# A change to a kernel

A Trainium2 kernel in raw Bass. Each change is traced through the code before it is run; then its result is given, and at the end why.

## The inputs

From the reference program:

~~~python
D_MODEL = 1024
BATCH = 1
SEQ = 512
DEPTH = 2
DEC_BATCH = 8
DEC_SEQ = 4
PAST_LEN = 1024
PAGE_SIZE = 128
M_HEADS = 4
M_HEAD_DIM = D_MODEL // 8
M_WIDTH = M_HEADS * M_HEAD_DIM
CONV_WIDTH = 4
M_CHUNK = 64
A_HEAD_DIM = 64
A_HEADS = (D_MODEL // 2) // A_HEAD_DIM
A_KV_HEADS = A_HEADS // 2
A_GROUP = A_HEADS // A_KV_HEADS
A_WIDTH = A_HEADS * A_HEAD_DIM
A_KV_WIDTH = A_KV_HEADS * A_HEAD_DIM
IDX_HEADS = 8
IDX_DIM = 64
TOPK_MAX = 256
Q_BLOCK = 128
ROPE_THETA = 10000.0
D_FF = ((8 * D_MODEL // 3 + 255) // 256) * 256
NORM_EPS = 1e-6
PROJ_SPLITS = (M_WIDTH, M_WIDTH, M_WIDTH, M_WIDTH, M_HEADS, M_HEADS,
               A_WIDTH, A_KV_WIDTH, A_KV_WIDTH, IDX_HEADS * IDX_DIM, IDX_DIM, IDX_HEADS)
D_IN = sum(PROJ_SPLITS)
MIX_WIDTH = M_WIDTH + A_WIDTH
kernel_name = "hybrid_mlstm_dsa_decoder_step"
_drawn_inputs = setup_inputs
def setup_inputs(seed: int = 0) -> dict:
    key = jax.random.key(seed)
    ks = jax.random.split(key, 24)
    n_pages = PAST_LEN // PAGE_SIZE
    n_used = DEC_BATCH * n_pages
    n_pool = n_used + n_used // 4
    def nrm(k, shape, scale=1.0):
        return scale * jax.random.normal(k, shape, jnp.float32)
    page_table = jax.random.permutation(ks[5], n_pool)[:n_used].reshape(DEC_BATCH, n_pages).astype(jnp.int32)
    b_gate = jnp.concatenate([nrm(ks[13], (DEPTH, M_HEADS), 0.1),
                              3.0 + nrm(ks[14], (DEPTH, M_HEADS), 0.5)], axis=-1)
    return {
        "x_prompt": nrm(ks[0], (BATCH, SEQ, D_MODEL)),
        "x_sample": nrm(ks[1], (DEC_BATCH, DEC_SEQ, D_MODEL)),
        "cache_k": nrm(ks[2], (DEPTH, n_pool, PAGE_SIZE, A_KV_HEADS, A_HEAD_DIM)),
        "cache_v": nrm(ks[3], (DEPTH, n_pool, PAGE_SIZE, A_KV_HEADS, A_HEAD_DIM)),
        "cache_kidx": nrm(ks[4], (DEPTH, n_pool, PAGE_SIZE, IDX_DIM)),
        "page_table": page_table,
        "state_C": nrm(ks[6], (DEPTH, DEC_BATCH, M_HEADS, M_HEAD_DIM, M_HEAD_DIM), 0.1),
        "state_n": nrm(ks[7], (DEPTH, DEC_BATCH, M_HEADS, M_HEAD_DIM), 0.1),
        "state_m": nrm(ks[8], (DEPTH, DEC_BATCH, M_HEADS)),
        "state_conv": nrm(ks[9], (DEPTH, DEC_BATCH, CONV_WIDTH - 1, 2 * M_WIDTH)),
        "g_mix": 1.0 + nrm(ks[10], (DEPTH, D_MODEL), 0.1),
        "w_in": nrm(ks[11], (DEPTH, D_MODEL, D_IN), D_MODEL ** -0.5),
        "conv_w": nrm(ks[12], (DEPTH, CONV_WIDTH, 2 * M_WIDTH), CONV_WIDTH ** -0.5),
        "b_gate": b_gate,
        "g_mout": 1.0 + nrm(ks[15], (DEPTH, M_WIDTH), 0.1),
        "g_q": 1.0 + nrm(ks[16], (DEPTH, A_HEAD_DIM), 0.1),
        "g_k": 1.0 + nrm(ks[17], (DEPTH, A_HEAD_DIM), 0.1),
        "w_out": nrm(ks[18], (DEPTH, MIX_WIDTH, D_MODEL), MIX_WIDTH ** -0.5),
        "g_ffn": 1.0 + nrm(ks[19], (DEPTH, D_MODEL), 0.1),
        "w_gate_up": nrm(ks[20], (DEPTH, D_MODEL, 2 * D_FF), D_MODEL ** -0.5),
        "w_down": nrm(ks[21], (DEPTH, D_FF, D_MODEL), D_FF ** -0.5),
    }
def setup_inputs(seed=0):
    import zlib
    import numpy as np
    out = dict(_drawn_inputs(seed))
    spreads = {}
    factors = {'g_q': 2.869}
    for name, (base, spread) in spreads.items():
        noise = np.random.default_rng([zlib.crc32(name.encode()), seed]).standard_normal(out[name].shape)
        drawn = base * np.exp(spread * noise) if base else spread * noise
        out[name] = __import__('jax').numpy.asarray(drawn.astype(out[name].dtype))
    for name, factor in factors.items():
        out[name] = (out[name] * factor).astype(out[name].dtype)
    return out
~~~

## The kernel

This version passes the check below. Parts that the changes do not touch are left out, as marked.

~~~python
from contextlib import ExitStack
import concourse.bass as bass
from concourse import mybir
F32 = mybir.dt.float32
I32 = mybir.dt.int32
ACT = mybir.ActivationFunctionType
ALU = mybir.AluOpType
AX = mybir.AxisListType
P = 128
D = 1024
KT = D // P
SEQ = 512
DB, DT = 8, 4
NS = DB * DT
T = SEQ + NS
HALF = T // 2
DEPTH = 2
PAGE = 128
PAGES = 8
PAST = PAGE * PAGES
POOL = DB * PAGES * 5 // 4
MH = 4
KVH, QH, IH, HD = 4, 8, 8, 64
DFF = 2816
FT = DFF // P
EPS = 1e-6
NEG = -1e30
GONE = -3e38
KEYS = PAST + NS
TOPK_P, TOPK_S = 128, 256
TILES = [(0, P), (P, P), (2 * P, P), (3 * P, P), (SEQ, NS)]
MQ, MK, MV, MO, MI, AQ, AK, IQ, IK = 0, 512, 1024, 1536, 2048, 2056, 2568, 3080, 3592
D_IN = 3664
SLABS = ([("small", 0, 80)]
# ... lines 35 to 39 left out
OUT0 = CONV0 + 8
FFN0 = OUT0 + 8
DOWN0 = FFN0 + 2 * FT
SLOTS = {"small": 1, "tok": 3, "conv": 4, "out": 4, "ffn": 4, "down": 1}
def slots_before(i):
    return sum(SLOTS[kind] for kind, _, _ in SLABS[:i])
STORES = 2 + DB + 1 + 2
CONST = [("ident", P), ("ones", P), ("cos", 160), ("sin", 160), ("bcm", NS), ("blk", DB), ("rep", 2 * P),
         ("sel", MH * P), ("newpen", NS), ("pen0", P)]
CAT = {}
NCONST = 0
# ... lines 51 to 53 left out
def build(nc, A, O):
    ctx = ExitStack()
    with ctx:
        def sb(name, cols, rows=P, dt=F32):
            return ctx.enter_context(nc.sbuf_tensor(name, [rows, cols], dt))
        layer_semaphores = []
        def sem(name, layer=True):
            s = ctx.enter_context(nc.semaphore(name))
            if layer:
                layer_semaphores.append(s)
            return s
# ... lines 65 to 86 left out
        s_out_free = sem("out_free")
# ... lines 88 to 92 left out
        s_c_new = sem("c_new")
# ... lines 94 to 101 left out
        s_raw_zeroed = sem("raw_zeroed")
        s_conv_silu = sem("conv_silu")
        s_k_scaled = sem("k_scaled")
        s_sd = sem("sd")
        s_sd_masked = sem("sd_masked")
        s_act_chain = sem("act_chain")
        s_conv_z = sem("conv_z")
        s_sq1 = sem("sq1")
        s_sum1 = sem("sum1")
        s_rstd1 = sem("rstd1")
# ... lines 112 to 124 left out
        s_qk_rstd = sem("qk_rstd")
        s_tail_turned = sem("tail_turned")
        s_c0_turned = sem("c0_turned")
        s_cq_done = sem("cq_done")
        s_c0_copied = sem("c0_copied")
        s_s_dt = sem("s_dt")
        s_s_de = sem("s_de")
# ... lines 132 to 149 left out
        s_s_exp = sem("s_exp")
        s_s_pt = sem("s_pt")
        s_s_ptc = sem("s_ptc")
        s_sq2 = sem("sq2")
        s_sum2 = sem("sum2")
        s_rstd2 = sem("rstd2")
        s_xn2_ready = sem("xn2_ready")
        s_up_free = sem("up_free")
        s_gate_silu = sem("gate_silu")
        s_xn_ready = sem("xn_ready")
# ... lines 160 to 162 left out
        s_gate_cols_turned = sem("gate_cols_turned")
        s_gate_cols_ready = sem("gate_cols_ready")
        s_conv_done = sem("conv_done")
        s_ktok_copied = sem("ktok_copied")
        s_ktok_turned = sem("ktok_turned")
        s_sscore_copied = sem("sscore_copied")
        s_s_small = sem("s_small")
        s_cq_copied = sem("cq_copied")
        s_cq_turned = sem("cq_turned")
        s_s_sd = sem("s_sd")
        s_s_num = sem("s_num")
        s_kmask_ready = sem("kmask_ready")
        s_u_sum = sem("u_sum")
        s_s_num_read = sem("s_num_read")
        s_n_sum = sem("n_sum")
        s_negm_bc = sem("negm_bc")
# ... lines 179 to 200 left out
        xn = sb("xn", KT * T)
# ... lines 202 to 204 left out
        cq = sb("cq", KT * T)
# ... lines 206 to 208 left out
        R4 = sb("R4", 4224)
# ... lines 210 to 222 left out
        psum = ctx.enter_context(nc.psum_tensor("psum", [P, 8 * 512], F32))
        def ps(bank, n=1):
            return psum[:, 512 * bank:512 * (bank + n)]
        def const(name, rows=P):
            a, n = CAT[name]
            return con[0:rows, a:a + n]
        ident, ones = const("ident"), const("ones")
        xv = x[:, :].rearrange("p (k t) -> p k t", k=KT)
        xnv = xn[:, :].rearrange("p (k t) -> p k t", k=KT)
        cqv = cq[:, :].rearrange("p (k t) -> p k t", k=KT)
# ... lines 233 to 236 left out
        mv = proj[:, 8720:11300].rearrange("p (t h c) -> p t h c", t=5, h=MH)
# ... lines 238 to 240 left out
        kw = xn[:, 0:2560].rearrange("p (t h d) -> p t h d", t=5, h=MH)
# ... lines 242 to 244 left out
        c0 = qk2[:, :].rearrange("p (b h d) -> p b h d", b=DB, h=MH)
# ... lines 246 to 254 left out
        sd = R4[:, 0:2048].rearrange("p (s t) -> p s t", s=4)
        dtmp = R4[:, 2048:3072].rearrange("p (s t) -> p s t", s=2)
        ct = R4[:, 3072:4096].rearrange("p (s t) -> p s t", s=2)
        kmask = R4[0:NS, 2048:3072]
        wP = small[:, 0:32].rearrange("p (t h) -> p t h", t=4)
        wS = small[:, 32:96].rearrange("p (g c) -> p g c", g=2)
        qiTs = small[0:HD, 96:352].rearrange("p (b c) -> p b c", b=DB)
# ... lines 262 to 269 left out
        cqs, dec_bc = small[:, P:2 * P], small[:, 256:288]
# ... lines 271 to 291 left out
        def page_buffer(early, late, b):
            buf = early if b % 4 < 2 else late
            return buf[:, 2048 * (b % 2):2048 * (b % 2) + 2048].rearrange("p (g c) -> p g c", g=PAGES)
        def k_pages(b):
            return page_buffer(ring[:, 0:4096], cq, b)
        def v_pages(b):
            return page_buffer(ring[:, 4096:8192], R4, b)
        k_in = (s_kpage_in0, s_kpage_in1, s_kpage_in2, s_kpage_in3)
        v_in = (s_vpage_in0, s_vpage_in1, s_vpage_in2, s_vpage_in3)
        def sig(f):
            return R4[:, T * (1 + f % 2):T * (1 + f % 2) + T].rearrange("p (h t) -> p h t", h=2)
        def slab_view(i):
            kind, _, n = SLABS[i]
            base = 4096 * (i % 2)
            nk = FT if kind == "down" else KT
            cols = 512 if kind == "ffn" else n
            return ring[:, base:base + nk * cols].rearrange("p (k n) -> p k n", k=nk)
        def slab_arrived(eng, i):
            pieces = sum(2 if SLABS[j][0] in ("small", "ffn") else 1 for j in range(i % 2, i + 1, 2))
            eng.wait_ge(s_slab_in_even if i % 2 == 0 else s_slab_in_odd, 16 * pieces)
# ... lines 312 to 336 left out
                def page(i):
                    return bass.ds(l * POOL + sp.value_load(pages[0:1, i:i + 1], min_val=0, max_val=POOL - 1), 1)
                def load_index_keys(b):
                    for g in range(PAGES):
                        src = A["cache_kidx"][page(b * PAGES + g), :, :].rearrange("a p d -> p (a d)")
                        sp.dma_start(ki_pages[:, b % 2, g, :], src).then_inc(s_kipage_in0 if b % 2 == 0 else s_kipage_in1, 16)
# ... lines 343 to 379 left out
                def load_pages(b, names):
                    for g in range(PAGES):
                        at = page(b * PAGES + g)
                        for name in names:
                            buf, sem = (k_pages(b), k_in[b % 4]) if name == "cache_k" else (v_pages(b), v_in[b % 4])
                            sp.dma_start(buf[:, g, :], A[name][at, :, :].rearrange("a p d -> p (a d)")).then_inc(sem, 16)
                def load_both(b):
                    load_pages(b, ("cache_k", "cache_v"))
# ... lines 388 to 420 left out
        def pool_layer(block, l):
            @block.gpsimd
            def _(pool):
                pool.memset(mv[:, 0:4, :, P:P + 1], 1.0)
                pool.memset(mv[0:NS, 4, :, P:P + 1], 1.0).then_inc(s_ones_set, 1)
                for j in range(3):
                    pool.wait_ge(s_scored, j + 1)
                    blk = penv[:, j, (j + 1) * P:(j + 2) * P]
                    pool.affine_select(out=blk, in_=blk, compare_op=ALU.is_ge, fill=NEG, base=0,
                                       pattern=[[-1, P]], channel_multiplier=1).then_inc(s_masked, 1)
                pool.wait_ge(s_qk_ready, 1)
                pool.wait_ge(s_sscore, 1)
                for m in range(8):
                    ins = pool.memset(raw[m][:, 0:3], 0.0)
                ins.then_inc(s_raw_zeroed, 1)
                for m in range(MH, 2 * MH):
                    pool.wait_ge(s_conv_silu, m + 1)
                    pool.tensor_scalar(cqv[:, m, :], cqv[:, m, :], P ** -0.5, None, ALU.mult).then_inc(s_k_scaled, 1)
                for n in range(4 * MH):
                    s = n % 4
                    pool.wait_ge(s_sd, n + 1)
                    blk = sd[:, s, P * s:P * s + P]
                    pool.affine_select(out=blk, in_=blk, compare_op=ALU.is_ge, fill=0.0, base=0,
                                       pattern=[[1, P]], channel_multiplier=-1).then_inc(s_sd_masked, 1)
        def act_layer(block, l):
            @block.scalar
            def _(act):
                chain = [0]
                def step(ins):
                    chain[0] += 1
                    ins.then_inc(s_act_chain, 1)
                    act.wait_ge(s_act_chain, chain[0])
                def norm(squares, summed, rstd_ready, out):
                    act.activation(cq[:, :], x[:, :], ACT.Square).then_inc(squares, 1)
                    act.wait_ge(summed, 1)
                    step(act.activation(out, ps(4, 2).rearrange("p (h t) -> p h t", h=2)[:, :, 0:HALF], ACT.Ln,
                                        bias=eps[:, :], scale=1.0 / D))
                    act.activation(out, out, ACT.Exp, scale=-0.5).then_inc(rstd_ready, 1)
                def slot(n):
                    act.wait_ge(s_out_done, n + 1)
                    return ps(2 * (n % 2), 2)
                def token_slab(n, parts):
                    for i in range(3):
                        src = slot(n + i).rearrange("p (t c) -> p t c", t=2)
                        for c, m, dst in parts:
                            if i < 2:
                                ins = act.activation(dst[:, 2 * i:2 * i + 2], like(src[:, :, c:c + m], dst, 1), ACT.Copy)
                            else:
                                ins = act.activation(dst[0:NS, 4], like(src[0:NS, 0, c:c + m], dst, 0), ACT.Copy)
                        ins.then_inc(s_out_free, 1)
                def like(src, dst, free):
                    if len(dst.shape) == 3:
                        return src
                    if free:
                        return src.rearrange("p t (h d) -> p t h d", h=dst.shape[2])
                    return src.rearrange("p (h d) -> p h d", h=dst.shape[2])
                def token_group(n, i, m, dst, func):
                    src = slot(n + i).rearrange("p (t c) -> p t c", t=2)
                    if i < 2:
                        ins = act.activation(dst[:, 2 * i:2 * i + 2], like(src[:, :, 0:m], dst, 1), func)
                    else:
                        ins = act.activation(dst[0:NS, 4], like(src[0:NS, 0, 0:m], dst, 0), func)
                    ins.then_inc(s_out_free, 1)
                def conv_silu(m):
                    act.wait_ge(s_conv_z, m + 1)
                    act.activation(cqv[:, m, :], cqv[:, m, :], ACT.Silu).then_inc(s_conv_silu, 1)
                rstd = R4[:, 0:T].rearrange("p (h t) -> p h t", h=2)
                norm(s_sq1, s_sum1, s_rstd1, rstd)
                src = slot(0)[:, 0:400].rearrange("p (t c) -> p t c", t=5)
                act.activation(g80[:, 0:4, :], src[:, 0:4, :], ACT.Copy)
                act.activation(g80[0:NS, 4, :], src[0:NS, 4, :], ACT.Copy).then_inc(s_out_free, 1)
                token_slab(1, [(0, 512, qi[:, :, 0:8, :])])
                token_slab(4, [(0, 512, qk[:, :, 0:8, :])])
# ... lines 494 to 580 left out
                for h in range(MH):
                    act.wait_ge(s_mix_turned, h + 1)
                    if h == 0:
                        act.wait_ge(s_c_new, MH)
                        act.wait_ge(s_stored, 16 * STORES)
                    act.activation(mixv[:, h, :], ps(2 * (h % 2), 2)[:, 0:T], ACT.Copy).then_inc(s_mix_copied, 1)
# ... lines 587 to 615 left out
                    act.wait_ge(s_s_pt, g + 1)
                    act.activation(s_pt[:, 0:8, :].rearrange("p g c -> p (g c)"), ps(3, 2), ACT.Copy)
                    act.activation(s_pt[0:NS, 8, :], ps(5)[0:NS, 0:P], ACT.Copy).then_inc(s_s_ptc, 1)
                act.wait_ge(s_out_free, OUT0 + KT)
                norm(s_sq2, s_sum2, s_rstd2, rstd)
                for f in range(FT):
                    act.wait_ge(s_out_done, FFN0 + 2 * f + 1)
                    if f == 0:
                        act.wait_ge(s_xn2_ready, 1)
                    if f >= 2:
                        act.wait_ge(s_up_free, f - 1)
                    act.activation(sig(f), ps(0, 2).rearrange("p (h t) -> p h t", h=2)[:, :, 0:HALF], ACT.Silu).then_inc(s_gate_silu, 1)
        def tensor_layer(block, l):
            @block.tensor
            def _(pe):
                def slot(n):
                    if n > FFN0 + 1 and n < DOWN0:
                        pe.wait_ge(s_up_free if n % 2 else s_gate_silu, (n - FFN0) // 2)
                    elif n >= DOWN0:
                        pe.wait_ge(s_out_free, n - 1 - 2 * FT)
                    elif n >= 2:
                        pe.wait_ge(s_out_free, n - 1)
                    return ps(2 * (n % 2), 2)
                def token_tile(i, n, t):
                    if t == 0:
                        slab_arrived(pe, i)
                    w = slab_view(i)
                    out = slot(n + t // 2) if t % 2 == 0 else ps(2 * ((n + t // 2) % 2), 2)
                    c, r = TILES[t]
                    for k in range(KT):
                        mm = pe.matmul(out[0:r, 512 * (t % 2):512 * (t % 2) + 512], xnv[:, k, c:c + r], w[:, k, :],
                                       start=(k == 0), stop=(k == KT - 1))
                    if t in (1, 3, 4):
                        mm.then_inc(s_out_done, 1)
                def token_slab(i, n):
                    for t in range(5):
                        token_tile(i, n, t)
                def feature_tile(i, n, c, src):
                    slab_arrived(pe, i)
                    w = slab_view(i)
                    nk = w.shape[1]
                    out = slot(n)
                    for k in range(nk):
                        for hf in range(2):
                            mm = pe.matmul(out[:, 512 * hf:512 * hf + HALF], w[:, k, c:c + P],
                                           src[:, k, HALF * hf:HALF * hf + HALF], start=(k == 0), stop=(k == nk - 1))
                    mm.then_inc(s_out_done, 1)
                def sum_squares(squares, done):
                    pe.wait_ge(squares, 1)
                    for hf in range(2):
                        for k in range(KT):
                            mm = pe.matmul(ps(4 + hf)[:, 0:HALF], ones, cqv[:, k, HALF * hf:HALF * hf + HALF],
                                           start=(k == 0), stop=(k == KT - 1))
                    mm.then_inc(done, 1)
                pe.wait_ge(s_vec_in, 16 * 5)
                pe.transpose(ps(6)[:, 0:80], vec[0:80, :], ident[0:80, 0:80])
                for m in range(8):
                    mm = pe.transpose(ps(7)[:, 24 * m:24 * m + 24], R4[0:24, 3072 + P * m:3072 + P * m + P], ident[0:24, 0:24])
                mm.then_inc(s_conv_state_turned, 1)
                sum_squares(s_sq1, s_sum1)
                pe.wait_ge(s_xn_ready, 1)
                slab_arrived(pe, 0)
                out = slot(0)
                for t, (c, r) in enumerate(TILES):
                    for k in range(KT):
                        mm = pe.matmul(out[0:r, 80 * t:80 * t + 80], xnv[:, k, c:c + r], slab_view(0)[:, k, :],
                                       start=(k == 0), stop=(k == KT - 1))
                mm.then_inc(s_out_done, 1)
                token_slab(1, 1)
                pe.wait_ge(s_out_free, 1)
                pe.wait_ge(s_rstd1, 1)
                pe.wait_ge(s_vec_copied, 1)
# ... lines 688 to 773 left out
                for g in range(9):
# ... lines 775 to 781 left out
                    if g >= 1:
                        h, b0 = (g - 1) // 2, 4 * ((g - 1) % 2)
                        pe.wait_ge(s_c0_copied, g)
                        for i in range(4):
                            b = b0 + i
                            mm = pe.matmul(ps(6)[:, NS * h + DT * b:NS * h + DT * b + DT], ct[:, (g - 1) % 2, P * i:P * i + P],
                                           cqv[:, h, s0 + DT * b:s0 + DT * b + DT], start=True, stop=True)
                        mm.then_inc(s_cq_done, 1)
                for h in range(MH):
                    q, k = cqv[:, h, s0:T], cqv[:, MH + h, s0:T]
# ... lines 792 to 802 left out
                pe.wait_ge(s_s_sd, 1)
                pe.wait_ge(s_ktok_copied, 5)
                pe.wait_ge(s_ones_set, 1)
                for h in range(MH):
                    mm = pe.matmul(ps(2, 2)[0:NS, 256 * h:256 * h + P + 1], sds[:, h, :], mv[0:NS, 4, h, :], start=True, stop=True)
                mm.then_inc(s_s_num, 1)
                for h in range(MH):
                    pe.wait_ge(s_kmask_ready, h + 1)
                    if h >= 1:
                        pe.wait_ge(s_c_new, h)
                    for hf in range(2):
                        mm = pe.matmul(ps(hf), mv[0:NS, 4, h, 0:P], kmask[:, 512 * hf:512 * hf + 512], start=True, stop=True)
                    mm.then_inc(s_u_sum, 1)
                pe.wait_ge(s_s_num_read, 1)
                pe.matmul(ps(5)[0:DB, :], const("blk", NS), kw[0:NS, 4, :, :].rearrange("p h d -> p (h d)"), start=True, stop=True)\
                  .then_inc(s_n_sum, 1)
                pe.wait_ge(s_c_new, MH)
                pe.wait_ge(s_n_new, 1)
                def mem_score(n):
                    h, s = n // 4, n % 4
                    if s == 0:
                        if h >= 2:
                            pe.wait_ge(s_dtmp_ready, 4 * (h - 1))
                        pe.matmul(ps(h % 2), const("sel", MH)[:, P * h:P * h + P], negM[:, 0:SEQ], start=True, stop=True).then_inc(s_negm_bc, 1)
                    if n >= 2:
                        pe.wait_ge(s_sd, n - 1)
                    pe.matmul(ps(2 + n % 2)[:, 0:SEQ - P * s], cqv[:, MH + h, P * s:P * s + P], cqv[:, h, P * s:SEQ],
                              start=True, stop=True).then_inc(s_mem_s, 1)
                mem_score(0)
                mem_score(1)
# ... lines 833 to 876 left out
                def turn_out(j):
                    pe.wait_ge(s_a_tok, j + 1)
                    if j >= 1:
                        pe.wait_ge(s_a_copied, j)
                    for f in range(4):
                        mm = pe.transpose(ps(6)[:, P * f:P * f + P], atok[:, P * f:P * f + P], ident)
                    mm.then_inc(s_a_turned, 1)
# ... lines 884 to 957 left out
                pe.wait_ge(s_mix_ready, 1)
                for m in range(8):
                    feature_tile(8 + m // 4, OUT0 + m, P * (m % 4), mixv)
                sum_squares(s_sq2, s_sum2)
                pe.wait_ge(s_xn2_ready, 1)
                for f in range(FT):
                    feature_tile(10 + f // 2, FFN0 + 2 * f, P * (f % 2), xnv)
                    feature_tile(10 + f // 2, FFN0 + 2 * f + 1, 2 * P + P * (f % 2), xnv)
# ... lines 966 to 968 left out
        def vector_layer(block, l):
            @block.vector
            def _(dve):
                chain = [0]
                def step(ins):
                    chain[0] += 1
                    ins.then_inc(s_dve_chain, 1)
                    dve.wait_ge(s_dve_chain, chain[0])
                def spread(ap, shape, at):
                    return ap.unsqueeze(at).broadcast_to(shape)
# ... lines 979 to 982 left out
                def apply_norm(rstd, g0, ready):
                    for k in range(KT):
                        ins = dve.scalar_tensor_tensor(out=xnv[:, k, :], in0=xv[:, k, :], scalar=vT[:, g0 + k:g0 + k + 1],
                                                       in1=rstd, op0=ALU.mult, op1=ALU.mult)
                    ins.then_inc(ready, 1)
                rstd = R4[:, 0:T]
                dve.wait_ge(s_rstd1, 1)
                apply_norm(rstd, 32, s_xn_ready)
                dve.wait_ge(s_out_free, 1)
                dve.tensor_copy(qi[:, 0:4, 8, :], g80[:, 0:4, 8:72])
                dve.tensor_copy(qi[0:NS, 4, 8, :], g80[0:NS, 4, 8:72])
# ... lines 994 to 999 left out
                def rope(buf, h0, nh, tmp):
                    for tiles, r in ((slice(0, 4), P), (slice(4, 5), NS)):
# ... lines 1002 to 1013 left out
                        step(dve.tensor_tensor(b, b, as_, ALU.add))
                dve.wait_ge(s_out_free, 4)
                rope(qi, 0, 9, R4)
                dve.tensor_copy(qi[:, 0:4, 9, :], qi[:, 0:4, 8, :]).then_inc(s_qi_roped, 1)
                dve.wait_ge(s_gate_turned, 1)
                dve.wait_ge(s_gate_in, 16 * 4)
                dve.tensor_scalar(gr[:, 0, :], ps(4, 2)[0:MH, 0:T], bgate[:, 0:1], None, ALU.add)
                dve.tensor_scalar(gr[:, 1, :], ps(6, 2)[0:MH, 0:T], bgate[:, 1:2], None, ALU.add).then_inc(s_gate_read, 1)
                dve.wait_ge(s_gate_read, 1)
                dve.wait_ge(s_gate_log, 1)
# ... lines 1024 to 1028 left out
                def seqs(row):
                    return row[:, SEQ:T].rearrange("p (b t) -> p b t", b=DB)
# ... lines 1031 to 1058 left out
                def pick(scores, rows, topk):
                    for _ in range(topk // 8):
                        step(dve.max(m8[0:rows, :], scores))
                        step(dve.match_replace(scores, m8[0:rows, :], scores, GONE))
                    step(dve.tensor_scalar(scores, scores, GONE / 2, NEG, ALU.is_gt, ALU.mult))
# ... lines 1064 to 1086 left out
                dve.tensor_copy(pen_s[:, 0:PAST], ps(4, 2)[0:NS, :])
                dve.tensor_tensor(pen_s[:, PAST:KEYS], ps(7)[0:NS, 0:NS], const("newpen", NS), ALU.add).then_inc(s_sscore_copied, 1)
                dve.wait_ge(s_sscore_copied, 1)
                def pick_sample(rounds):
                    for _ in range(rounds):
                        step(dve.max(m8[0:NS, :], pen_s[:, :]))
                        step(dve.match_replace(pen_s[:, :], m8[0:NS, :], pen_s[:, :], GONE))
                for m in range(8):
                    r_ = raw[m]
                    hist = r_[:, 3 + SEQ:571].rearrange("p (b c) -> p b c", b=DB)
                    step(dve.tensor_copy(hist[:, :, 0:3], convst[:, 24 * m:24 * m + 24].rearrange("p (b j) -> p b j", b=DB)))
                    dve.wait_ge(s_out_free, CONV0 + m + 1)
                    if m == 0:
                        dve.wait_ge(s_raw_zeroed, 1)
# ... lines 1101 to 1114 left out
                def columns(t, rows, q):
                    return acol[0:rows, t, q, :]
                for t, (_, r) in enumerate(TILES):
                    dve.wait_ge(s_ktok_turned, t + 1)
                    if t == 0:
                        dve.wait_ge(s_out_done, OUT0)
                    dve.tensor_tensor(kw[0:r, t, :, :], ps(2 + t % 2)[0:r, :].rearrange("p (h d) -> p h d", h=MH),
                                      columns(t, r, 2).unsqueeze(2).broadcast_to([r, MH, P]), ALU.mult).then_inc(s_ktok_copied, 1)
                dve.wait_ge(s_s_small, 1)
                for h in range(MH):
                    ins = dve.tensor_scalar(sds[:, h, :], ps(4)[0:NS, P + NS * h:P + NS * h + NS], acol[0:NS, 4, 0, h:h + 1], 0.0, ALU.add, ALU.min)
                ins.then_inc(s_s_dt, 1)
                dve.tensor_copy(dec_bc, ps(4)[:, 2 * P:2 * P + NS])
                dve.wait_ge(s_cq_done, 8)
                dve.tensor_copy(cqs, ps(6)[:, 0:P]).then_inc(s_cq_copied, 1)
                dve.wait_ge(s_s_de, 1)
                step(dve.tensor_tensor(sds, sds, ps(4)[0:NS, 0:P].rearrange("p (h t) -> p h t", h=MH), ALU.mult))
                dve.tensor_tensor(sds, sds, const("bcm", NS).unsqueeze(1).broadcast_to([NS, MH, NS]), ALU.mult).then_inc(s_s_sd, 1)
                wi = gcols[0:NS, 60:64]
                nqm = R4[0:NS, 0:NS].rearrange("p (h b) -> p h b", h=MH)
# ... lines 1135 to 1144 left out
                step(dve.tensor_tensor(den[0:NS, 4, :], den[0:NS, 4, :], num_s[:, :, P], ALU.add))
                dve.tensor_tensor(htok[0:NS, 4, :, :], htok[0:NS, 4, :, :], num_s[:, :, 0:P], ALU.add).then_inc(s_s_num_read, 1)
                for h in range(MH):
                    if h >= 1:
                        dve.wait_ge(s_u_sum, h)
                    dve.tensor_tensor(kmask.rearrange("p (b d) -> p b d", b=DB), kw[0:NS, 4, h, :].unsqueeze(1).broadcast_to([NS, DB, P]),
                                      const("blk", NS).unsqueeze(2).broadcast_to([NS, DB, P]), ALU.mult).then_inc(s_kmask_ready, 1)
                    step(dve.tensor_tensor(c0[:, :, h, :], c0[:, :, h, :], dec_bc[:, DB * h:DB * h + DB].unsqueeze(2).broadcast_to([P, DB, P]), ALU.mult))
                    dve.wait_ge(s_u_sum, h + 1)
                    dve.tensor_tensor(c0[:, :, h, :], c0[:, :, h, :], ps(0, 2).rearrange("p (b d) -> p b d", b=DB), ALU.add).then_inc(s_c_new, 1)
                dve.wait_ge(s_n0_in, 16)
                nr = nrow.rearrange("p (h d) -> p h d", h=MH)
                step(dve.tensor_tensor(nr, nr, decT.unsqueeze(2).broadcast_to([DB, MH, P]), ALU.mult))
                dve.wait_ge(s_n_sum, 1)
                dve.tensor_tensor(nr, nr, ps(5)[0:DB, :].rearrange("p (h d) -> p h d", h=MH), ALU.add).then_inc(s_n_new, 1)
                def decays(n):
                    h, s = n // 4, n % 4
                    dve.wait_ge(s_negm_bc, h + 1)
                    if n >= 2:
                        dve.wait_ge(s_sd, n - 1)
                    dve.tensor_scalar(dtmp[:, n % 2, P * s:SEQ], ps(h % 2)[:, P * s:SEQ], acol[:, s, 0, h:h + 1], 0.0,
                                      ALU.add, ALU.min).then_inc(s_dtmp_ready, 1)
                def values(h):
                    dve.wait_ge(s_num, h + 1)
                    out = ps(4 + 2 * (h % 2), 2).rearrange("p (t c) -> p t c", t=4)
                    d, nq = den[:, 0:4, h], out[:, :, P]
                    step(dve.tensor_copy(d, nq))
                    step(dve.scalar_tensor_tensor(out=d, in0=d, scalar=-1.0, in1=nq, op0=ALU.mult, op1=ALU.max))
                    step(dve.tensor_tensor(d, d, acol[:, 0:4, 1, h], ALU.max))
                    step(dve.reciprocal(d, d))
                    dve.tensor_tensor(htok[:, 0:4, h, :], out[:, :, 0:P], d.unsqueeze(2).broadcast_to([P, 4, P]), ALU.mult).then_inc(s_num_read, 1)
                decays(0)
                for n in range(4 * MH):
# ... lines 1178 to 1226 left out
                def copy_out(j):
                    dve.wait_ge(s_a_turned, j + 1)
                    dve.tensor_copy(mixv[:, 4:8, P * j:P * j + P], ps(6).rearrange("p (f t) -> p f t", f=4)).then_inc(s_a_copied, 1)
                for n in range(4 * QH + 1):
# ... lines 1231 to 1245 left out
                    if n >= QH and n % QH == 2 or n == 4 * QH:
# ... lines 1247 to 1252 left out
                        dve.tensor_tensor(atok.rearrange("p (h d) -> p h d", h=QH), ps(4 + j % 2).rearrange("p (h d) -> p h d", h=QH),
                                          a_sum[:, j % 2, :].unsqueeze(2).broadcast_to([P, QH, HD]), ALU.mult).then_inc(s_a_tok, 1)
                        if j >= 1:
                            copy_out(j - 1)
# ... lines 1257 to 1270 left out
                def halves(n):
                    dve.wait_ge(s_out_done, n + 1)
                    return ps(2 * (n % 2), 2).rearrange("p (h t) -> p h t", h=2)[:, :, 0:HALF]
                for m in range(KT):
                    v = xv[:, m, :].rearrange("p (h t) -> p h t", h=2)
                    dve.tensor_tensor(v, v, halves(OUT0 + m), ALU.add).then_inc(s_out_free, 1)
                dve.wait_ge(s_out_free, OUT0 + KT)
                dve.wait_ge(s_rstd2, 1)
                apply_norm(R4[:, 0:T], 40, s_xn2_ready)
                dve.wait_ge(s_xn2_ready, 1)
                for f in range(FT):
                    dve.wait_ge(s_gate_silu, f + 1)
                    dve.tensor_tensor(hid[:, f, :].rearrange("p (h t) -> p h t", h=2), sig(f), halves(FFN0 + 2 * f + 1), ALU.mult).then_inc(s_up_free, 1)
                dve.wait_ge(s_up_free, FT)
                for m in range(KT):
                    v = xv[:, m, :].rearrange("p (h t) -> p h t", h=2)
                    dve.tensor_tensor(v, v, halves(DOWN0 + m), ALU.add).then_inc(s_out_free, 1)
                dve.wait_ge(s_out_free, FFN0 + KT)
        xtok = proj[:, 0:5 * D].rearrange("p (t d) -> p t d", t=5)
        with nc.Block() as block:
            @block.sync
            def _(sp):
                sp.dma_start(con[:, :], A["consts"][:, :]).then_inc(s_const_in, 16)
                sp.dma_start(xtok[:, 0:4, :], A["x_prompt"][0, :, :].rearrange("(t p) d -> p t d", p=P)).then_inc(s_x_in, 16)
                sp.dma_start(xtok[0:NS, 4, :], A["x_sample"][:, :, :].rearrange("b t d -> (b t) d")).then_inc(s_x_in, 16)
                sp.dma_start(pages[:, :], A["page_table"][:, :].rearrange("(a b) g -> a (b g)", a=1)).then_inc(s_x_in, 16)
            @block.tensor
            def _(pe):
                pe.wait_ge(s_const_in, 16)
                pe.wait_ge(s_x_in, 48)
                for k in range(KT):
                    if k >= 4:
                        pe.wait_ge(s_x_copied, k - 3)
                    for t, (c, r) in enumerate(TILES):
                        mm = pe.transpose(ps(2 * (k % 4), 2)[:, c:c + r], xtok[0:r, t, P * k:P * k + P], ident[0:r, 0:r])
                    mm.then_inc(s_x_turned, 1)
            @block.vector
            def _(dve):
                dve.memset(eps[:, :], EPS)
                for k in range(KT):
                    dve.wait_ge(s_x_turned, k + 1)
                    dve.tensor_copy(xv[:, k, :], ps(2 * (k % 4), 2)[:, 0:T]).then_inc(s_x_copied, 1)
                dve.wait_ge(s_x_copied, KT)
        with nc.Fori(0, DEPTH) as l:
            with nc.Block() as layer:
# ... lines 1316 to 1326 left out
            def _(pe):
                for t, (c, r) in enumerate(TILES):
                    if t >= 4:
                        pe.wait_ge(s_y_copied, t - 3)
                    for k in range(KT):
                        mm = pe.transpose(ps(2 * (t % 4), 2)[0:r, P * k:P * k + P], xv[:, k, c:c + r], ident)
                    mm.then_inc(s_y_turned, 1)
            @block.vector
            def _(dve):
                for t, (c, r) in enumerate(TILES):
                    dve.wait_ge(s_y_turned, t + 1)
                    dve.tensor_copy(xtok[0:r, t, :], ps(2 * (t % 4), 2)[0:r, :]).then_inc(s_y_copied, 1)
            @block.sync
            def _(sp):
                for t, (c, r) in enumerate(TILES):
                    sp.wait_ge(s_y_copied, t + 1)
                    dst = O["y_p"][0, c:c + r, :] if t < 4 else O["y_s"][:, :, :].rearrange("b t d -> (b t) d")
                    sp.dma_start(dst, xtok[0:r, t, :]).then_inc(s_y_stored, 16)
                sp.wait_ge(s_y_stored, 16 * 5)
_OUTS = [("y_p", (1, SEQ, D)), ("y_s", (DB, DT, D)),
# ... lines 1347 to 1350 left out
_INS = ["x_prompt", "x_sample", "cache_k", "cache_v", "cache_kidx", "page_table", "state_C", "state_n", "state_m", "state_conv",
        "g_mix", "w_in", "conv_w", "b_gate", "g_mout", "g_q", "g_k", "w_out", "g_ffn", "w_gate_up", "w_down"]
def _constants():
    import numpy as np
    c = np.zeros((P, NCONST), np.float32)
    def put(name, value):
        a, n = CAT[name]
        c[:value.shape[0], a:a + n] = value.reshape(value.shape[0], n)
# ... lines 1359 to 1362 left out
    pos = np.concatenate([np.arange(SEQ), np.tile(PAST + np.arange(DT), DB), np.zeros(P - NS)]).astype(np.float32)
# ... lines 1364 to 1381 left out
def kernel(**inputs):
# ... lines 1383 to 1392 left out
    for n, a in data.items():
        arrays[f"in_{n}_dram"] = a
        A[n] = nc.dram_tensor(f"in_{n}_dram", a.shape, mybir.dt.from_np(a.dtype), kind="ExternalInput").ap()
    for n, shape in _OUTS:
        O[n] = nc.dram_tensor(f"out_{n}_dram", shape, F32, kind="ExternalOutput").ap()
# ... lines 1398 to 1401 left out
~~~

## The check

Each version is built for the chip and then run in the instruction-level simulator with its race detector on. The run must end, and the outputs must be finite and agree with the reference within bounds. A version can fail by a data race, a semaphore race, a deadlock, NaN or inf, wrong values, a read of memory that it has not written, or a refusal by the build. The simulator fills memory that was never written with NaN and refuses most reads of bytes that still belong to an earlier tile. The race detector takes semaphore waits and drains, with what follows from them, as order. Queue order serves between TensorE's matmuls and transposes, except in the row-tile case below; on another engine it does not order a compute instruction's write after an earlier compute instruction's read, whatever the distance. It also counts as data races, when nothing orders them, two engines on one PSUM bank and 32-partition quadrant, reads included; two matmuls from different row tiles of one tiling mode into one bank and quadrant; and two Pool instructions in which different Q7 cores both read or both write the same 16 partitions, the cores being counted from each operand's start partition. A wait on an engine's compute instruction covers its earlier compute instructions. Most reads of SBUF or PSUM bytes last written under another tensor's name are refused, padding included.

## Change 1, to the kernel above

~~~diff
--- before.py
+++ after.py
@@ -102,9 +102,16 @@
         s_raw_zeroed = sem("raw_zeroed")
         s_conv_silu = sem("conv_silu")
         s_k_scaled = sem("k_scaled")
+        s_kmask_ready = sem("kmask_ready")
+        s_ktok_copied = sem("ktok_copied")
+        s_dec_copied = sem("dec_copied")
+        s_cq_done = sem("cq_done")
+        s_c_decayed = sem("c_decayed")
+        s_u_sum = sem("u_sum")
         s_sd = sem("sd")
         s_sd_masked = sem("sd_masked")
         s_act_chain = sem("act_chain")
+        s_sq2 = sem("sq2")
         s_conv_z = sem("conv_z")
         s_sq1 = sem("sq1")
         s_sum1 = sem("sum1")
@@ -125,7 +132,6 @@
         s_qk_rstd = sem("qk_rstd")
         s_tail_turned = sem("tail_turned")
         s_c0_turned = sem("c0_turned")
-        s_cq_done = sem("cq_done")
         s_c0_copied = sem("c0_copied")
         s_s_dt = sem("s_dt")
         s_s_de = sem("s_de")
@@ -150,7 +156,6 @@
         s_s_exp = sem("s_exp")
         s_s_pt = sem("s_pt")
         s_s_ptc = sem("s_ptc")
-        s_sq2 = sem("sq2")
         s_sum2 = sem("sum2")
         s_rstd2 = sem("rstd2")
         s_xn2_ready = sem("xn2_ready")
@@ -163,7 +168,6 @@
         s_gate_cols_turned = sem("gate_cols_turned")
         s_gate_cols_ready = sem("gate_cols_ready")
         s_conv_done = sem("conv_done")
-        s_ktok_copied = sem("ktok_copied")
         s_ktok_turned = sem("ktok_turned")
         s_sscore_copied = sem("sscore_copied")
         s_s_small = sem("s_small")
@@ -171,8 +175,6 @@
         s_cq_turned = sem("cq_turned")
         s_s_sd = sem("s_sd")
         s_s_num = sem("s_num")
-        s_kmask_ready = sem("kmask_ready")
-        s_u_sum = sem("u_sum")
         s_s_num_read = sem("s_num_read")
         s_n_sum = sem("n_sum")
         s_negm_bc = sem("negm_bc")
@@ -255,7 +257,7 @@
         sd = R4[:, 0:2048].rearrange("p (s t) -> p s t", s=4)
         dtmp = R4[:, 2048:3072].rearrange("p (s t) -> p s t", s=2)
         ct = R4[:, 3072:4096].rearrange("p (s t) -> p s t", s=2)
-        kmask = R4[0:NS, 2048:3072]
+        kmask = (R4[0:NS, 2048:3072], R4[0:NS, 1024:2048])
         wP = small[:, 0:32].rearrange("p (t h) -> p t h", t=4)
         wS = small[:, 32:96].rearrange("p (g c) -> p g c", g=2)
         qiTs = small[0:HD, 96:352].rearrange("p (b c) -> p b c", b=DB)
@@ -436,6 +438,20 @@
                 for m in range(MH, 2 * MH):
                     pool.wait_ge(s_conv_silu, m + 1)
                     pool.tensor_scalar(cqv[:, m, :], cqv[:, m, :], P ** -0.5, None, ALU.mult).then_inc(s_k_scaled, 1)
+                def mask_keys(h):
+                    pool.tensor_tensor(kmask[h % 2].rearrange("p (b d) -> p b d", b=DB), kw[0:NS, 4, h, :].unsqueeze(1).broadcast_to([NS, DB, P]),
+                                       const("blk", NS).unsqueeze(2).broadcast_to([NS, DB, P]), ALU.mult).then_inc(s_kmask_ready, 1)
+                pool.wait_ge(s_ktok_copied, 5)
+                mask_keys(0)
+                mask_keys(1)
+                pool.wait_ge(s_dec_copied, 1)
+                pool.wait_ge(s_cq_done, 8)
+                for h in range(MH):
+                    pool.tensor_tensor(c0[:, :, h, :], c0[:, :, h, :], dec_bc[:, DB * h:DB * h + DB].unsqueeze(2).broadcast_to([P, DB, P]), ALU.mult)\
+                        .then_inc(s_c_decayed, 1)
+                    if h < 2:
+                        pool.wait_ge(s_u_sum, h + 1)
+                        mask_keys(h + 2)
                 for n in range(4 * MH):
                     s = n % 4
                     pool.wait_ge(s_sd, n + 1)
@@ -451,7 +467,10 @@
                     ins.then_inc(s_act_chain, 1)
                     act.wait_ge(s_act_chain, chain[0])
                 def norm(squares, summed, rstd_ready, out):
-                    act.activation(cq[:, :], x[:, :], ACT.Square).then_inc(squares, 1)
+                    for k in range(KT):
+                        if squares is s_sq2:
+                            act.wait_ge(s_out_free, OUT0 + k + 1)
+                        act.activation(cqv[:, k, :], xv[:, k, :], ACT.Square).then_inc(squares, 1)
                     act.wait_ge(summed, 1)
                     step(act.activation(out, ps(4, 2).rearrange("p (h t) -> p h t", h=2)[:, :, 0:HALF], ACT.Ln,
                                         bias=eps[:, :], scale=1.0 / D))
@@ -616,12 +635,11 @@
                     act.wait_ge(s_s_pt, g + 1)
                     act.activation(s_pt[:, 0:8, :].rearrange("p g c -> p (g c)"), ps(3, 2), ACT.Copy)
                     act.activation(s_pt[0:NS, 8, :], ps(5)[0:NS, 0:P], ACT.Copy).then_inc(s_s_ptc, 1)
-                act.wait_ge(s_out_free, OUT0 + KT)
                 norm(s_sq2, s_sum2, s_rstd2, rstd)
                 for f in range(FT):
                     act.wait_ge(s_out_done, FFN0 + 2 * f + 1)
                     if f == 0:
-                        act.wait_ge(s_xn2_ready, 1)
+                        act.wait_ge(s_xn2_ready, KT)
                     if f >= 2:
                         act.wait_ge(s_up_free, f - 1)
                     act.activation(sig(f), ps(0, 2).rearrange("p (h t) -> p h t", h=2)[:, :, 0:HALF], ACT.Silu).then_inc(s_gate_silu, 1)
@@ -656,28 +674,32 @@
                     nk = w.shape[1]
                     out = slot(n)
                     for k in range(nk):
+                        if n == FFN0:
+                            pe.wait_ge(s_xn2_ready, k + 1)
                         for hf in range(2):
                             mm = pe.matmul(out[:, 512 * hf:512 * hf + HALF], w[:, k, c:c + P],
                                            src[:, k, HALF * hf:HALF * hf + HALF], start=(k == 0), stop=(k == nk - 1))
                     mm.then_inc(s_out_done, 1)
-                def sum_squares(squares, done):
-                    pe.wait_ge(squares, 1)
+                def sum_squares(squares, k):
+                    pe.wait_ge(squares, k + 1)
                     for hf in range(2):
-                        for k in range(KT):
-                            mm = pe.matmul(ps(4 + hf)[:, 0:HALF], ones, cqv[:, k, HALF * hf:HALF * hf + HALF],
-                                           start=(k == 0), stop=(k == KT - 1))
-                    mm.then_inc(done, 1)
+                        mm = pe.matmul(ps(4 + hf)[:, 0:HALF], ones, cqv[:, k, HALF * hf:HALF * hf + HALF],
+                                       start=(k == 0), stop=(k == KT - 1))
+                    return mm
                 pe.wait_ge(s_vec_in, 16 * 5)
                 pe.transpose(ps(6)[:, 0:80], vec[0:80, :], ident[0:80, 0:80])
                 for m in range(8):
                     mm = pe.transpose(ps(7)[:, 24 * m:24 * m + 24], R4[0:24, 3072 + P * m:3072 + P * m + P], ident[0:24, 0:24])
                 mm.then_inc(s_conv_state_turned, 1)
-                sum_squares(s_sq1, s_sum1)
-                pe.wait_ge(s_xn_ready, 1)
+                for k in range(KT):
+                    mm = sum_squares(s_sq1, k)
+                mm.then_inc(s_sum1, 1)
                 slab_arrived(pe, 0)
                 out = slot(0)
                 for t, (c, r) in enumerate(TILES):
                     for k in range(KT):
+                        if t == 0:
+                            pe.wait_ge(s_xn_ready, k + 1)
                         mm = pe.matmul(out[0:r, 80 * t:80 * t + 80], xnv[:, k, c:c + r], slab_view(0)[:, k, :],
                                        start=(k == 0), stop=(k == KT - 1))
                 mm.then_inc(s_out_done, 1)
@@ -806,14 +828,14 @@
                 for h in range(MH):
                     mm = pe.matmul(ps(2, 2)[0:NS, 256 * h:256 * h + P + 1], sds[:, h, :], mv[0:NS, 4, h, :], start=True, stop=True)
                 mm.then_inc(s_s_num, 1)
+                pe.wait_ge(s_s_num_read, 1)
                 for h in range(MH):
                     pe.wait_ge(s_kmask_ready, h + 1)
-                    if h >= 1:
-                        pe.wait_ge(s_c_new, h)
+                    if h >= 2:
+                        pe.wait_ge(s_c_new, h - 1)
                     for hf in range(2):
-                        mm = pe.matmul(ps(hf), mv[0:NS, 4, h, 0:P], kmask[:, 512 * hf:512 * hf + 512], start=True, stop=True)
+                        mm = pe.matmul(ps(2 * (h % 2) + hf), mv[0:NS, 4, h, 0:P], kmask[h % 2][:, 512 * hf:512 * hf + 512], start=True, stop=True)
                     mm.then_inc(s_u_sum, 1)
-                pe.wait_ge(s_s_num_read, 1)
                 pe.matmul(ps(5)[0:DB, :], const("blk", NS), kw[0:NS, 4, :, :].rearrange("p h d -> p (h d)"), start=True, stop=True)\
                   .then_inc(s_n_sum, 1)
                 pe.wait_ge(s_c_new, MH)
@@ -958,8 +980,10 @@
                 pe.wait_ge(s_mix_ready, 1)
                 for m in range(8):
                     feature_tile(8 + m // 4, OUT0 + m, P * (m % 4), mixv)
-                sum_squares(s_sq2, s_sum2)
-                pe.wait_ge(s_xn2_ready, 1)
+                    if m >= 2:
+                        sum_squares(s_sq2, m - 2)
+                sum_squares(s_sq2, KT - 2)
+                sum_squares(s_sq2, KT - 1).then_inc(s_sum2, 1)
                 for f in range(FT):
                     feature_tile(10 + f // 2, FFN0 + 2 * f, P * (f % 2), xnv)
                     feature_tile(10 + f // 2, FFN0 + 2 * f + 1, 2 * P + P * (f % 2), xnv)
@@ -984,7 +1008,7 @@
                     for k in range(KT):
                         ins = dve.scalar_tensor_tensor(out=xnv[:, k, :], in0=xv[:, k, :], scalar=vT[:, g0 + k:g0 + k + 1],
                                                        in1=rstd, op0=ALU.mult, op1=ALU.mult)
-                    ins.then_inc(ready, 1)
+                        ins.then_inc(ready, 1)
                 rstd = R4[:, 0:T]
                 dve.wait_ge(s_rstd1, 1)
                 apply_norm(rstd, 32, s_xn_ready)
@@ -1124,7 +1148,7 @@
                 for h in range(MH):
                     ins = dve.tensor_scalar(sds[:, h, :], ps(4)[0:NS, P + NS * h:P + NS * h + NS], acol[0:NS, 4, 0, h:h + 1], 0.0, ALU.add, ALU.min)
                 ins.then_inc(s_s_dt, 1)
-                dve.tensor_copy(dec_bc, ps(4)[:, 2 * P:2 * P + NS])
+                dve.tensor_copy(dec_bc, ps(4)[:, 2 * P:2 * P + NS]).then_inc(s_dec_copied, 1)
                 dve.wait_ge(s_cq_done, 8)
                 dve.tensor_copy(cqs, ps(6)[:, 0:P]).then_inc(s_cq_copied, 1)
                 dve.wait_ge(s_s_de, 1)
@@ -1145,13 +1169,9 @@
                 step(dve.tensor_tensor(den[0:NS, 4, :], den[0:NS, 4, :], num_s[:, :, P], ALU.add))
                 dve.tensor_tensor(htok[0:NS, 4, :, :], htok[0:NS, 4, :, :], num_s[:, :, 0:P], ALU.add).then_inc(s_s_num_read, 1)
                 for h in range(MH):
-                    if h >= 1:
-                        dve.wait_ge(s_u_sum, h)
-                    dve.tensor_tensor(kmask.rearrange("p (b d) -> p b d", b=DB), kw[0:NS, 4, h, :].unsqueeze(1).broadcast_to([NS, DB, P]),
-                                      const("blk", NS).unsqueeze(2).broadcast_to([NS, DB, P]), ALU.mult).then_inc(s_kmask_ready, 1)
-                    step(dve.tensor_tensor(c0[:, :, h, :], c0[:, :, h, :], dec_bc[:, DB * h:DB * h + DB].unsqueeze(2).broadcast_to([P, DB, P]), ALU.mult))
+                    dve.wait_ge(s_c_decayed, h + 1)
                     dve.wait_ge(s_u_sum, h + 1)
-                    dve.tensor_tensor(c0[:, :, h, :], c0[:, :, h, :], ps(0, 2).rearrange("p (b d) -> p b d", b=DB), ALU.add).then_inc(s_c_new, 1)
+                    dve.tensor_tensor(c0[:, :, h, :], c0[:, :, h, :], ps(2 * (h % 2), 2).rearrange("p (b d) -> p b d", b=DB), ALU.add).then_inc(s_c_new, 1)
                 dve.wait_ge(s_n0_in, 16)
                 nr = nrow.rearrange("p (h d) -> p h d", h=MH)
                 step(dve.tensor_tensor(nr, nr, decT.unsqueeze(2).broadcast_to([DB, MH, P]), ALU.mult))
@@ -1277,7 +1297,7 @@
                 dve.wait_ge(s_out_free, OUT0 + KT)
                 dve.wait_ge(s_rstd2, 1)
                 apply_norm(R4[:, 0:T], 40, s_xn2_ready)
-                dve.wait_ge(s_xn2_ready, 1)
+                dve.wait_ge(s_xn2_ready, KT)
                 for f in range(FT):
                     dve.wait_ge(s_gate_silu, f + 1)
                     dve.tensor_tensor(hid[:, f, :].rearrange("p (h t) -> p h t", h=2), sig(f), halves(FFN0 + 2 * f + 1), ALU.mult).then_inc(s_up_free, 1)
~~~

### Trace

1. The hunks, in order.
- Semaphores: `s_kmask_ready`, `s_ktok_copied`, `s_cq_done`, `s_u_sum`, `s_sq2` are declared earlier; `s_dec_copied` and `s_c_decayed` are new.
- `kmask` becomes two buffers, `R4[0:NS, 2048:3072]` and `R4[0:NS, 1024:2048]`.
- Pool gains `mask_keys` and the decay of `c0`.
- `norm` squares per k with 8 increments and waits `s_out_free` per k for layer part 2; the wait on `OUT0 + KT` goes; ACT waits `s_xn2_ready` for KT.
- PE: per-k waits in `feature_tile` at FFN0, a per-k `sum_squares`, per-k waits on `s_xn_ready` for the small slab.
- PE state update: the `s_s_num_read` wait moves up; banks 0-1 and 2-3 alternate.
- PE output projection: `sum_squares` is interleaved with its tiles, banks 4-5.
- DVE: `apply_norm` increments each k; `dec_bc` copy signals; mask and decay leave DVE; the last wait becomes KT.

2. Semaphores. Each moved name has its old declaration removed: `s_sq2`, `s_cq_done`, `s_ktok_copied`, `s_kmask_ready`, `s_u_sum`. Two are added in total. All are layer semaphores, so they join `layer_semaphores`. The clearing code is left out; the printed list takes any length.

3. Does the second `kmask` collide with other users of `R4`? Pool writes both halves after `pool.wait_ge(s_ktok_copied, 5)`, earlier than DVE's old write, which followed `s_s_num_read`. Live then: `ct` at 3072:4096, outside. `nqm` is `R4[0:NS, 0:NS]`, columns 0:32, outside. `rope` temporaries and any conv temporaries of DVE precede the fifth `kw` multiply on DVE, so the wait covers them. `raw` is hidden; 8 buffers of 571 columns are 4568, over R4's 4224, so it does not sit wholly there. `negM` is read by `mem_score` for h = 1 to 3 while `sd` and `dtmp` fill, so it cannot be in 0:3072. Lines 1135 to 1144 and the tail staging are left out, so what else they touch cannot be shown.

4. After the masks, `decays(0)` writes `dtmp`, columns 2048:3072, and later code writes `sd`, columns 0:2048. DVE has by then waited `s_u_sum` 4 through `dve.wait_ge(s_u_sum, h + 1)`. PE's fourth group waited `s_kmask_ready` 4. Both Pool's writes and PE's reads of both buffers are thus ordered before the overwrite.

5. The mask loop by hand. Pool: masks 0 and 1 raise `s_kmask_ready` to 2; decay 0; wait u_sum 1; mask 2 into buffer 0; decay 1; wait u_sum 2; mask 3 into buffer 1; decays 2 and 3. PE: h=0 needs ready 1, h=1 needs ready 2 with no `s_c_new` wait; h=2 needs ready 3 and c_new 1; h=3 needs ready 4 and c_new 2. DVE h=0 needs c_decayed 1 and u_sum 1. PE's u_sum 1 and 2 rest only on `s_s_num_read` and masks 0 and 1, so no cycle forms. Mask 2 overwrites buffer 0 after PE's h=0 reads, by u_sum 1. Mask 3 likewise after u_sum 2.

6. PSUM for the state update. Could h=1 overwrite `num_s` in banks 2-3? PE now waits `s_s_num_read` before any h; that increment is on the `htok` add, the last printed reader, after the stepped `den` add. h=0 in banks 0-1 formerly waited `s_kmask_ready` 1, which followed that same add on DVE, so no earlier reader is lost. h=2 returns to banks 0-1 after c_new 1, and h=3 to banks 2-3 after c_new 2, each the DVE add that read them. `mem_score(0)` and `(1)` use banks 0, 2 and 3 after c_new 4. The bank 5 matmul still follows `s_s_num_read`.

7. `c0` on Pool. The g loop of nine ends with `s_cq_done` 8, so PE's transposes of `c0`, earlier in PE's queue, are complete at Pool's wait. The loads were waited for by that PE work. `dec_bc` is written by DVE and signalled by `s_dec_copied`. The DVE add waits `s_c_decayed` h+1 where a `step` used to serve. Who overwrites `dec_bc` later? Anything behind c_new 4 is behind decay 4. Users of `small` ordered otherwise are not printed.

8. Are the Pool operands legal? All are fp32 in SBUF (`kw`, `con`, `kmask`, `c0`, `small`), none in PSUM, which Pool cannot reach. Every operand starts at partition 0, so each Q7 core keeps its own 16 partitions and the core-to-core hazard described in the Trainium skill's "GPSIMD Engine Reference" does not appear. Each view has at most two free dims.

9. `kw[0:NS, 4]` is now read by Pool rather than DVE. A later overwrite of `xn` must follow that read. DVE has u_sum 4, which implies kmask_ready 4; PE has it directly.

10. `norm` for part 1. Eight squares raise `s_sq1` to 8; PE waits 1 to 8 with the k loop outermost, alternating banks 4 and 5. `start=(k == 0)` clears only the bank written, so the two groups are independent. `mm` returned for k=7 carries `s_sum1`.

11. `norm` for part 2. ACT square k waits `s_out_free` OUT0+k+1, which DVE raises on the add writing `xv[:, k, :]`. Could ACT overwrite late K pages in `cq`? OUT0+1 follows PE's tile OUT0, behind PE's attention work, and the DVE add, behind DVE's. Banks 4-5 are rewritten by PE only after `s_sq2` 1, which covers ACT's earlier PSUM reads and, through DVE's increment, DVE's.

12. Progress of that loop. At m=2 PE's slot needs out_free OUT0+1, then `sum_squares(.., 0)` needs square 0, needing the same value. At m=7 the slot needs OUT0+6 and sum 5 needs OUT0+6. Sums 6 and 7 need OUT0+7 and OUT0+8, both from tiles already issued. Banks 0-3 against 4-5 are disjoint, so the open groups do not clear each other. No deadlock.

13. FFN start. `slot(FFN0)` waits out_free OUT0+7; then k waits `s_xn2_ready` 1 to 8. Tile FFN0+1 follows with all 8 waited. The ACT and DVE waits are raised to KT.

14. First norm and `s_xn_ready`. At t=0 PE waits 1 to 8, so t=1 to 4 are covered. DVE's `rope` reuses `R4` after `s_out_free` 1, which comes through ACT and PE from `s_xn_ready` 8, so all eight reads of `rstd` precede the overwrite. Another waiter on `s_xn_ready` 1 in left-out lines would become early; none is printed, and PE's printed one is converted.

15. Weighing. No printed pair is left unordered, and no count is short. The riskiest new access is Pool's early write of `kmask[1]` in `R4[0:NS, 1024:2048]`; `pool.wait_ge(s_ktok_copied, 5)` closes it on entry and `dve.wait_ge(s_u_sum, h + 1)` on exit. The remaining risk is a hidden user of those columns, which could show as a data race or as wrong values. The forecast is a pass.

Verdict before the run: it passes the check (chance of passing: 79 in 100).

### Result

The version passed the check.

## Why change 1 passed

A near version failed with a data race:

~~~text
RaceCondition: Single-core race (core 0)
WRITE(xn) without proper synchronization with prior op READ(xn) which is PE instruction #1569, but this WRITE is only synchronized with PE instructions through #1568.
Prior Instruction I-5849 :  PE Matmult wait:S[out_free]>=31 out=[dt.float32@psum_set:[[4096, 128], [1, 272]]] in=[dt.float32@xn_set:[[4352, 128], [1, 272]], dt.float32@ring_set:[[8192, 128], [1, 128]]] start_tensor_calc=True stop_tensor_calc=False tile_size=(128, 128) tile_position=(0, 0) 
[cut]
~~~

From that version to this one:

~~~diff
--- before.py
+++ after.py
@@ -640,5 +640,5 @@
                     act.wait_ge(s_out_done, FFN0 + 2 * f + 1)
                     if f == 0:
-                        act.wait_ge(s_xn2_ready, 1)
+                        act.wait_ge(s_xn2_ready, KT)
                     if f >= 2:
                         act.wait_ge(s_up_free, f - 1)
@@ -675,4 +675,6 @@
                     out = slot(n)
                     for k in range(nk):
+                        if n == FFN0:
+                            pe.wait_ge(s_xn2_ready, k + 1)
                         for hf in range(2):
                             mm = pe.matmul(out[:, 512 * hf:512 * hf + HALF], w[:, k, c:c + P],
@@ -693,9 +695,10 @@
                     mm = sum_squares(s_sq1, k)
                 mm.then_inc(s_sum1, 1)
-                pe.wait_ge(s_xn_ready, 1)
                 slab_arrived(pe, 0)
                 out = slot(0)
                 for t, (c, r) in enumerate(TILES):
                     for k in range(KT):
+                        if t == 0:
+                            pe.wait_ge(s_xn_ready, k + 1)
                         mm = pe.matmul(out[0:r, 80 * t:80 * t + 80], xnv[:, k, c:c + r], slab_view(0)[:, k, :],
                                        start=(k == 0), stop=(k == KT - 1))
@@ -1006,5 +1009,5 @@
                         ins = dve.scalar_tensor_tensor(out=xnv[:, k, :], in0=xv[:, k, :], scalar=vT[:, g0 + k:g0 + k + 1],
                                                        in1=rstd, op0=ALU.mult, op1=ALU.mult)
-                    ins.then_inc(ready, 1)
+                        ins.then_inc(ready, 1)
                 rstd = R4[:, 0:T]
                 dve.wait_ge(s_rstd1, 1)
@@ -1295,5 +1298,5 @@
                 dve.wait_ge(s_rstd2, 1)
                 apply_norm(R4[:, 0:T], 40, s_xn2_ready)
-                dve.wait_ge(s_xn2_ready, 1)
+                dve.wait_ge(s_xn2_ready, KT)
                 for f in range(FT):
                     dve.wait_ge(s_gate_silu, f + 1)
~~~

The change drops the PE queue's `pe.wait_ge(s_xn2_ready, 1)` before the FFN loop. That wait kept the first FFN tile from reading `xn` before `apply_norm` had written it. The new lines `if n == FFN0: pe.wait_ge(s_xn2_ready, k + 1)`, with `ins.then_inc(ready, 1)` now inside the k loop, replace it: the matmuls on chunk k wait for the write of chunk k, and tile FFN0+1 comes after all eight waits.

The near version had neither. Its first FFN matmul carried only the slot wait, `S[out_free]>=31`, and read `xn` (272 columns, `start_tensor_calc=True`). `slot(FFN0)` asks for FFN0-1, which is OUT0+7, and says nothing about the norm. DVE's write of `xn` is ordered behind PE no further than through `s_rstd2`, hence `s_sum2`, which sits on the last `sum_squares` matmul. That is likely the #1568 of the message, with #1569 the next matmul, the k=0 read of tile FFN0. The checker's rule, shown in the message, is that the write needs an order with that read. The missing wait would also let a chip multiply stale `xn` (not run).

The early Pool writes are closed by `pool.wait_ge(s_ktok_copied, 5)`, and the banks by `pe.wait_ge(s_s_num_read, 1)` and `pe.wait_ge(s_c_new, h - 1)`.

The trace in hindsight. The forecast was right. Step 13 decided the place where the near version broke: it took `slot(FFN0)` at OUT0+7, then the waits 1 to 8 on `s_xn2_ready`, and saw tile FFN0+1 covered. Steps 5 and 12 recount correctly: `s_c_new` 1 and 2 for h=2 and h=3, and OUT0+6 for both the slot and sum 5 at m=7. Steps 3, 7 and 14 left doubts on unprinted lines: other users of `R4`, of `small`, and other waiters on `s_xn_ready`. The pass settles these for the checker; it does not show where the unprinted accesses lie.

To carry over. When one wait before a loop is replaced by per-chunk waits, check that the first consumer waits for each chunk's producer, and that its buffer-slot wait is not taken for a data wait. Check too that the producer now increments once per chunk and that every other waiter asks for the full count.
